# A change to a kernel

A Trainium2 kernel in raw Bass. Each change is traced through the code before it is run; then its result is given, and at the end why.

## The inputs

From the reference program:

~~~python
D_MODEL = 2048
BATCH = 1
SEQ = 256
DEPTH = 1
CHUNK = 64
D_MIX = D_MODEL
D_A = D_MIX // 2
D_B = D_MIX - D_A
GROUP_DIM = 64
N_GROUPS_A = D_A // GROUP_DIM
N_GROUPS_B = D_B // GROUP_DIM
CONV_A_WIDTH = 3
CONV_B_WIDTH = 31
D_IN = 3 * D_A + 2 * D_B
D_FF = 4 * D_MODEL
EPS = 1e-6
DEPTH_2 = 2
N_A_LAYERS = DEPTH_2 // 2
N_B_LAYERS = DEPTH_2 - N_A_LAYERS
RMS_EPS = 1e-6
E_A = D_MODEL
POOL_WINDOWS = (2, 4, 8, 16)
N_POOL_GROUPS = len(POOL_WINDOWS)
POOL_GROUP_DIM = E_A // N_POOL_GROUPS
HEAD_DIM = 128
HEADS_PER_GROUP = D_MODEL // HEAD_DIM
DILATED_PAIRS = ((128, 1), (512, 4), (2048, 16))
N_DIL_GROUPS = len(DILATED_PAIRS)
E_B = HEADS_PER_GROUP * HEAD_DIM
ROPE_THETA = 10000.0
NEG_INF = -1e30
_drawn_inputs = setup_inputs
def setup_inputs(seed=0):
    out = dict(first_inputs(seed))
    for name, value in second_inputs(seed + 1).items():
        if name != "x":
            out[name + "_2"] = value
    return out
def setup_inputs(seed=0):
    import zlib
    import numpy as np
    out = dict(_drawn_inputs(seed))
    spreads = {}
    factors = {'conv_b_bias': 2.733,
     'ln_b_gain': 5.51,
     'ln_b_bias': 6.906,
     'mix_post_gain': 3.548,
     'mlp_pre_gain': 4.074,
     'mlp_post_gain': 4.588,
     'norm_kv_2': 4.753,
     'norm_b_2': 4.571}
    for name, (base, spread) in spreads.items():
        noise = np.random.default_rng([zlib.crc32(name.encode()), seed]).standard_normal(out[name].shape)
        drawn = base * np.exp(spread * noise) if base else spread * noise
        out[name] = __import__('jax').numpy.asarray(drawn.astype(out[name].dtype))
    for name, factor in factors.items():
        out[name] = (out[name] * factor).astype(out[name].dtype)
    return out
~~~

## The kernel

This version passes the check below. Parts that the changes do not touch are left out, as marked.

~~~python
from contextlib import ExitStack
import numpy as np
import concourse.bass as bass
from concourse import mybir
from concourse.alu_op_type import AluOpType as ALU
F32 = mybir.dt.float32
F32R = mybir.dt.float32r
ACT = mybir.ActivationFunctionType
AX_X = mybir.AxisListType.X
P = 128
TOKENS = 256
HALVES = TOKENS // P
D = 2048
# ... lines 14 to 32 left out
SPLIT_SLOTS = 8
NARROW = 256
WIDE = 512
# ... lines 36 to 38 left out
PIECES = [slice(c, c + WIDE) for c in range(0, D, WIDE)]
# ... lines 40 to 61 left out
    def inc(self, *events, by=1):
        self.count += by
        for event in events:
            self.values[event] = self.count
        return self.sem, by
    def at(self, event):
        return self.sem, self.values[event] if self.counted else 1
# ... lines 69 to 94 left out
class Job:
    def __init__(self, weight, first_tile, tiles, c0, wide):
# ... lines 97 to 102 left out
        for k in range(first_tile, first_tile + tiles, self.per_unit):
            rows = weight[k * P:(k + self.per_unit) * P, c0:c0 + width]
            self.units.append((rows.rearrange("(k p) n -> p k n", p=P), self.per_unit))
# ... lines 106 to 108 left out
def build(nc, t, out):
    ctx = ExitStack()
    with ctx:
# ... lines 112 to 114 left out
        def signal(name):
            signals.append(Signal(ctx.enter_context(nc.semaphore(name))))
            return signals[-1]
# ... lines 118 to 122 left out
        resid = sb("resid", [P, HALVES, D])
        wide_rows = sb("wide_rows", [P, HALVES, D])
# ... lines 125 to 139 left out
        scratch = sb("scratch", [P, 4096 + P])
        partial = sb("partial", [P, 2, BANK])
        value = sb("value", [P, 2, BANK])
        banks = ctx.enter_context(nc.psum_tensor("job_banks", [P, 4, BANK], F32))
        aux = ctx.enter_context(nc.psum_tensor("aux_banks", [P, 4, BANK], F32))
        raw_ready = [signal(f"raw_ready{i}") for i in range(RAW_SLOTS)]
        vectors_ready = signal("vectors_ready")
        const_ready = signal("const_ready")
        gains_ready = signal("gains_ready")
        ident_ready = signal("ident_ready")
        x_ready = [signal(f"x_ready{i}") for i in range(HALVES)]
        row_ready = [signal(f"row_ready{i}") for i in range(2)]
        spilled = [signal(f"residual_spilled{i}") for i in range(HALVES)]
        reloaded = signal("residual_reloaded")
        stored = signal("output_stored")
        unit_used = signal("unit_used")
        rows_turned = signal("rows_turned")
        gains_turned = signal("gains_turned")
        features_turned = signal("features_turned")
        averaged = signal("averaged")
        scored = signal("scored")
        weights_turned = signal("weights_turned")
        attended = signal("attended")
        high_done = signal("high_done")
        x_high = signal("x_high")
        part_copied = signal("part_copied")
        squared = signal("squared")
        kept = signal("kept")
        conv_begun = signal("conv_begun")
        tapped = signal("tapped")
        normed = signal("normed")
        gains_kept = signal("gains_kept")
        finished = signal("finished")
        squashed = signal("squashed")
        gate_scaled = signal("gate_scaled")
        centred_squared = signal("centred_squared")
        deviation = signal("deviation")
        exped = signal("exped")
        weighed = signal("weighed")
        pt_copied = signal("pt_copied")
        low_done = signal("low_done")
        x_low = signal("x_low")
        gathered = signal("gathered")
        taken = signal("taken")
        consts_made = signal("consts_made")
# ... lines 185 to 190 stand in the diff
        conv_b_done = signal("conv_b_done")
        conv_a_done = signal("conv_a_done")
        layer_normed = signal("layer_normed")
        product = signal("product")
        residual_added = signal("residual_added")
        pooled = signal("pooled")
        rotated = signal("rotated")
        softened = signal("softened")
        half_made = signal("half_made")
        rstd_made = signal("rstd_made")
        w_in, w_out, w_up, w_down = t["w_in"][0], t["w_out"][0], t["w_up"][0], t["w_down"][0]
        w_in_a, w_grp, w_out_a = t["w_in_a_2"][0], t["w_grp_a_2"][0], t["w_out_a_2"][0]
        w_k, w_v, w_in_b, w_out_b = t["w_k_2"], t["w_v_2"], t["w_in_b_2"][0], t["w_out_b_2"][0]
        def narrow_jobs(weight, tiles, c0, width):
            return [Job(weight, 0, tiles, c, False) for c in range(c0, c0 + width, NARROW)]
        def wide_jobs(weight, first_tile=0, tiles=KT):
            return [Job(weight, first_tile, tiles, c, True) for c in range(0, D, WIDE)]
        pairs = D_A // NARROW
        parts_in = [narrow_jobs(w_in, KT, i * D_A, D_A) for i in range(5)]
        mix_b = [j for i in range(pairs) for j in (parts_in[4][i], parts_in[3][i])]
        mix_a = [j for i in range(pairs) for j in (parts_in[1][i], parts_in[2][i], parts_in[0][i])]
        begun = [Job(w_out, 0, TILES_A, c * WIDE, True) for c in range(EARLY)]
        ended = [Job(w_out, TILES_A, TILES_A, c * WIDE, True) for c in range(EARLY)]
        proj = wide_jobs(w_out)[EARLY:]
        up = [narrow_jobs(w_up, KT, s * SUPER, SUPER) for s in range(SUPERS)]
        down = [wide_jobs(w_down, s * Z_TILES, Z_TILES) for s in range(SUPERS)]
        pool_u = narrow_jobs(w_in_a, KT, 0, D)
        pool_gate = narrow_jobs(w_in_a, KT, D, D)
        group_dim = D // N_POOL
        tiles_g = group_dim // P
        jobs_g = group_dim // NARROW
        grp = [narrow_jobs(w_grp[g], tiles_g, 0, group_dim) for g in range(N_POOL)]
        group_jobs = [j for g in grp for j in g]
        gates_and_groups = [("gate", 0, pool_gate[0])]
        for i in range(1, len(pool_gate)):
            gates_and_groups += [("gate", i, pool_gate[i]), ("group", i - 1, group_jobs[i - 1])]
        gates_and_groups.append(("group", len(group_jobs) - 1, group_jobs[-1]))
        proj_a = wide_jobs(w_out_a)
        keys = narrow_jobs(w_k, KT, 0, D)
        vals = wide_jobs(w_v)
        batches = D // NARROW
        by_group = [narrow_jobs(w_in_b, KT, g * D, D) for g in range(GROUPS)]
        queries = [[by_group[g][b] for g in range(GROUPS)] for b in range(batches)]
        gates = narrow_jobs(w_in_b, KT, GROUPS * D, D)
        proj_b = wide_jobs(w_out_b)
# ... lines 236 to 279 left out
        rows = [scratch[:, 0:D], scratch[:, D:2 * D]]
# ... lines 281 to 290 left out
        conv = wide_rows[:, 0, :].rearrange("p (j n) -> p j n", j=TILES_A)
        squares = wide_rows[:, 1, :].rearrange("p (j n) -> p j n", j=TILES_A)
# ... lines 293 to 298 left out
        silu_gate = wide_rows[:, :, :].rearrange("p h (j n) -> p (h j) n", n=TOKENS)
        key_t = resid[:, :, :].rearrange("p h (j n) -> p (h j) n", n=TOKENS)
# ... lines 301 to 344 left out
            n = 3 * (k - 1) + op
            return n * CONV_UNITS // CONV_OPS > max(n - 1, 0) * CONV_UNITS // CONV_OPS
        def convolve_pauses():
            for k in range(1, TAPS_OUT + 1):
                for op in range(3):
                    if pauses_before(k, op):
                        yield
            yield
        def sync(e):
            issued = 0
            def loads(upto):
                nonlocal issued
                while issued <= min(upto, total - 1):
                    n, slot = issued, issued % RAW_SLOTS
                    src, k = units[n]
                    dst = raw[:, slot, :].rearrange("p (k n) -> p k n", k=k)
                    if n >= RAW_SLOTS:
                        e.wait_ge(*low_done.at(n - RAW_SLOTS))
                    e.dma_start(dst, src).then_inc(*raw_ready[slot].inc(n, by=16))
                    issued += 1
            def through(job):
                loads(job.last + SPLIT_SLOTS + RAW_SLOTS - 1)
            def load_row(i, name, src):
                e.dma_start(rows[i], src.partition_broadcast(P)).then_inc(*row_ready[i].inc(name, by=16))
            x_in = t["x"][0].rearrange("(h p) n -> p h n", p=P)
            e.dma_start(resid[:, 0, :], x_in[:, 0, :]).then_inc(*x_ready[0].inc("x", by=16))
            load_row(0, "mix_pre", t["mix_pre_gain"][0])
            loads(RAW_SLOTS - 1)
            e.dma_start(resid[:, 1, :], x_in[:, 1, :]).then_inc(*x_ready[1].inc("x", by=16))
            loads(SPLIT_SLOTS - 1)
            small = [(staging[ROW_CONV_B:ROW_CONV_B + CONV_B, :], t["conv_b_w"][0]),
                     (staging[ROW_CONV_A:ROW_CONV_A + CONV_A, :], t["conv_a_w"][0]),
                     (staging[ROW_BIAS_B:ROW_BIAS_B + 1, :], t["conv_b_bias"]),
                     (staging[ROW_LN_GAIN:ROW_LN_GAIN + 1, :], t["ln_b_gain"]),
                     (staging[ROW_LN_BIAS:ROW_LN_BIAS + 1, :], t["ln_b_bias"]),
                     (staging[ROW_SCALE:ROW_SCALE + 2, :], t["scale_a_2"][0].rearrange("(a n) -> a n", a=2))]
            for dst, src in small:
                e.dma_start(dst, src).then_inc(*vectors_ready.inc("vectors", by=16))
            loads(SPLIT_SLOTS + RAW_SLOTS - 2)
            through(begun[-1])
            e.wait_ge(*x_low.at(("y_a", pairs - 1)))
            e.wait_ge(*x_low.at(("y_b", pairs - 1)))
            load_row(0, "mix_post", t["mix_post_gain"][0])
            load_row(1, "mlp_pre", t["mlp_pre_gain"][0])
            through(proj[-1])
# ... lines 390 to 396 stand in the diff
                             (counts[:, :, :], t["c_counts"])):
                e.dma_start(dst, src).then_inc(*const_ready.inc("consts", by=16))
            through(grp[0][-1])
            e.wait_ge(*x_low.at(("pooled", N_POOL - 1)))
            for i, src in enumerate((t["norm_kv_2"], t["norm_b_2"][0])):
                e.dma_start(gain_rows[i * KT:(i + 1) * KT, :], src.rearrange("(a n) -> a n", a=KT)).then_inc(
                    *gains_ready.inc("gains", by=16))
            through(grp[-1][-1])
            through(proj_a[-1])
            for i in range(HALVES):
                e.wait_ge(*squared.at(("x_a", len(proj_a) - 1, i)))
                e.dma_start(resid_dram[:, i, :], resid[:, i, :]).then_inc(*spilled[i].inc("x", by=16))
            through(gates[-2])
            e.wait_ge(*scored.at((HEADS - 1, 1)))
            load_row(0, "norm_f", t["norm_f_2"])
            for i in range(HALVES):
                e.wait_ge(*spilled[i].at("x"))
            e.dma_start(resid[:, :, :], resid_dram).then_inc(*reloaded.inc("x", by=16))
            through(proj_b[-1])
            for half in range(HALVES):
                for c in (2, 0, 3, 1):
                    cols = PIECES[c]
                    e.wait_ge(*(finished if c < 2 else row_scaled).at(("final", half, c)))
                    e.dma_start(out_v[:, half, cols], wide_rows[:, half, cols]).then_inc(*stored.inc("out", by=16))
            e.wait_ge(*stored.at("out"))
        def tensor(e):
            aside = Aside()
            seen = set()
            def x_there(event):
                if event is not None and event not in seen:
                    seen.add(event)
                    e.wait_ge(*x_low.at(event))
            def bank_free(job, part):
                if job.before[part] is not None:
                    before, its = job.before[part]
                    freed, event = before.freed[its]
                    e.wait_ge(*freed.at(event))
            def direct_unit(job, buf, first, u, comes):
                n = job.at + u
                s = n % SPLIT_SLOTS
                wh = high[:, s, :].rearrange("p (k n) -> p k n", n=NARROW)
                wl = low[:, s, :].rearrange("p (k n) -> p k n", n=NARROW)
                o, x = of_job(job), bufs[buf]
                e.wait_ge(*low_done.at(n))
                if u == 0:
                    bank_free(job, 0)
                for k in range(job.per_unit):
# ... lines 444 to 447 left out
                    for f in range(2):
                        cols = slice(f * P, (f + 1) * P)
                        e.matmul(o[:, f, :], wh[:, k, cols], xh, start=kt == 0 and f == 0, stop=False)
                        e.matmul(o[:, f, :], wh[:, k, cols], xl, start=False, stop=False)
                        made = e.matmul(o[:, f, :], wl[:, k, cols], xh, start=False,
# ... lines 453 to 491 left out
            def narrow_by_half(two, buf, comes, between, after=None):
# ... lines 493 to 499 left out
                for job in two:
# ... lines 501 to 503 left out
                    if after is not None and job is two[0]:
                        after()
# ... lines 506 to 537 left out
                first_pass(two, "a", by_four(name), last)
                run_all(turns)
                second_pass(two, "a", by_four(name), soon + last)
            def wide_unit(job, buf, first, u, half, opens, closes, comes):
                n = job.at + u
                s = n % SPLIT_SLOTS
                wh = high[:, s, :].rearrange("p (k n) -> p k n", n=WIDE)
                wl = low[:, s, :].rearrange("p (k n) -> p k n", n=WIDE)
                o, x = bank_at(2 * job.pair + half), bufs[buf]
                toks = slice(half * P, (half + 1) * P)
                if opens and u == 0:
                    bank_free(job, half)
                if half == 0:
                    e.wait_ge(*low_done.at(n))
                for k in range(job.per_unit):
                    kt = u * job.per_unit + k
                    x_there(comes(first + kt, half))
                    xh, xl = x[:, first + kt, 0, toks], x[:, first + kt, 1, toks]
                    e.matmul(o, xh, wh[:, k, :], start=opens and kt == 0, stop=False)
                    e.matmul(o, xh, wl[:, k, :], start=False, stop=False)
                    made = e.matmul(o, xl, wh[:, k, :], start=False, stop=closes and kt == job.tiles - 1)
                return made
            def wide(job, buf, comes, first=0, opens=True, closes=True):
                for u in range(job.count):
                    made = wide_unit(job, buf, first, u, 0, opens, closes, comes)
                    if u == job.count - 1:
                        made.then_inc(*unit_used.inc(("half", job.id)))
                    made = wide_unit(job, buf, first, u, 1, opens, closes, comes)
                    made.then_inc(*unit_used.inc(job.at + u))
                    aside.step()
            def wide_by_half(jobs, buf, comes, first, after_first):
                for half in range(HALVES):
                    for job in jobs:
                        for u in range(job.count):
                            made = wide_unit(job, buf, first, u, half, True, True, comes)
                            if half == 1:
                                made.then_inc(*unit_used.inc(job.at + u))
                                aside.step()
                            elif u == job.count - 1:
                                made.then_inc(*unit_used.inc(("half", job.id)))
                    if half == 0:
                        aside.begin(after_first())
            def turned(name, half, pause, each=1, before=None):
                for _ in range(pause):
# ... lines 582 to 588 stand in the diff
                        k = c * (WIDE // P) + i
                        made = e.transpose(aux[:, c, i * P:(i + 1) * P], n[:, k * P:(k + 1) * P], ident[:, :])
                    made.then_inc(*rows_turned.inc((name, half, c)))
                    if pause and (c + 1) % each == 0:
                        yield
            def by_four(name):
                return lambda k, h: (name, h, k // 4)
            e.wait_ge(*ident_ready.at("ident"))
            run_all(turned("mix", 0, 1))
            def features():
                e.wait_ge(*vectors_ready.at("vectors"))
                x_there(("mix", 1, 3))
                for j in range(TILES_A):
                    made = e.transpose(aux[:, 3, j * ROWS:(j + 1) * ROWS], staging[:, j * P:(j + 1) * P],
                                       ident[0:ROWS, 0:ROWS])
                made.then_inc(*features_turned.inc("features"))
            def mean_of(name, src, bank):
                e.wait_ge(*layer_normed.at(("summed", name)))
                e.matmul(aux[:, bank, 0:TOKENS], mean_ones[:, :], src, start=True, stop=True).then_inc(
                    *averaged.inc(name))
            def layer_norm():
                for _ in range(4):
                    yield
                e.wait_ge(*consts_made.at("ones"))
                mean_of("mean", squares[:, TILES_A - 1, :], 0)
                for _ in range(4):
                    yield
                mean_of("square", squares[:, 0, :], 1)
                yield
                yield
                for _ in range(pairs):
                    yield
            aside.begin(turned("mix", 1, 7, 4, ("mix", 0)))
            narrow_by_half(mix_b[0:2], "a", by_four("mix"), aside.finish, features)
            aside.add(convolve_pauses())
            for i in range(1, pairs):
                narrow(mix_b[2 * i], "a", by_four("mix"))
                narrow(mix_b[2 * i + 1], "a", by_four("mix"))
                aside.add(convolve_pauses())
            aside.add(layer_norm())
            for job in mix_a:
                narrow(job, "a", by_four("mix"))
            def mixed_comes(k, h):
                return ("y_a", k // 2) if k < TILES_A else ("y_b", (k - TILES_A) // 2)
# ... lines 633 to 697 left out
            def attend(head):
# ... lines 699 to 726 left out
                cols = slice(head * P, (head + 1) * P)
# ... lines 728 to 730 left out
                e.matmul(aux[:, 3, 0:TOKENS], wide_rows[:, 0, cols], pt_buf[:, 0:2 * P], start=True, stop=False)
                made = e.matmul(aux[:, 3, P:2 * P], wide_rows[:, 1, cols], pt_buf[:, 2 * P:3 * P],
# ... lines 733 to 757 left out
        def scalar(e):
# ... lines 759 to 790 left out
            def turned(name, half, buf, pause, each=1, free=None):
                for _ in range(pause):
                    yield
                for c in range(len(PIECES)):
# ... lines 795 to 806 left out
            def squares_of_x(half, pieces):
                e.wait_ge(*x_ready[half].at("x"))
                for c, cols in tuple(enumerate(PIECES))[pieces]:
                    squares_of([("mix", half, c)], half, c, resid[:, half, cols], wide_rows[:, half, cols])
# ... lines 811 to 922 left out
            def sums_of_squares(name, half):
                n, h = wide_rows[:, half, :], resid[:, half, :]
                for c, cols in enumerate(PIECES):
                    e.wait_ge(*residual_added.at((name, half, c)))
                    squares_of([(name, half, c)], half, c, h[:, cols], n[:, cols])
            after = proj[0].at + SPLIT_SLOTS
            square_last(0)
            highs(after + 3)
            e.wait_ge(*unit_used.at(mix_a[-1].last))
            for c in range(len(PIECES)):
                turned_piece("up", 0, c)
            square_last(1)
            highs(after + 4)
            for c in range(len(PIECES)):
                turned_piece("up", 1, c)
            highs(after + 5)
# ... lines 939 to 945 left out
            def take_down(s, c, half):
                job, dst = down[s][c], wide_rows[:, half, PIECES[c]]
# ... lines 948 to 957 left out
            highs(after + 6)
# ... lines 959 to 978 left out
            after = down[s][2].at + SPLIT_SLOTS
            take_down(s, 2, 0)
            take_down(s, 3, 0)
            highs(after)
            sums_of_squares("pool", 0)
            highs(after + 1)
            take_down(s, 2, 1)
            highs(after + 3)
# ... lines 987 to 989 left out
            highs(after + 4)
# ... lines 991 to 994 left out
            for c in range(len(PIECES)):
                turned_piece("pool", 1, c)
            highs(after + 6)
# ... lines 998 to 1032 left out
            def take_added(name, c, half):
                e.wait_ge(*taken.at((order_of(name)[c].id, half)))
                part_there(half)
                squares_of([(name, c, half)], half, c, resid[:, half, PIECES[c]], partial[:, half, :])
# ... lines 1037 to 1050 left out
            def first_keys():
                yield
                yield
                for c in range(len(PIECES)):
# ... lines 1055 to 1079 left out
            for c in range(1, len(PIECES)):
                split_keys(1, c)
            def keep_vals(c):
                job = vals[c]
                for half in range(HALVES):
# ... lines 1085 to 1087 left out
                    e.activation(wide_rows[:, half, PIECES[c]], banks[:, 2 * job.pair + half, :],
# ... lines 1089 to 1163 left out
            def final_norm(half):
                e.wait_ge(*rstd_made.at(("final", half)))
                for c in range(2):
                    n = wide_rows[:, half, PIECES[c]]
# ... lines 1168 to 1179 left out
        def vector(e):
# ... lines 1181 to 1183 left out
            def lows(upto):
                nonlocal lows_made
                while lows_made <= min(upto, total - 1):
                    n, r, s = lows_made, lows_made % RAW_SLOTS, lows_made % SPLIT_SLOTS
                    e.wait_ge(*high_done.at(n))
                    e.tensor_tensor(low[:, s, :], raw[:, r, :], high[:, s, :].bitcast(F32),
                                    ALU.subtract).then_inc(*low_done.inc(n))
                    lows_made += 1
            def freed(n):
                aside.step()
                lows(n + SPLIT_SLOTS)
# ... lines 1195 to 1204 left out
            def split(event, buf, kts, halves, src, scale=1.0):
# ... lines 1206 to 1209 left out
                else:
                    e.scalar_tensor_tensor(lo, src, scale, hi.bitcast(F32), ALU.mult, ALU.subtract).then_inc(
                        *x_low.inc(event))
            def mean_squares(name, half, summed):
                e.wait_ge(*squared.at(summed))
                e.wait_ge(*consts_made.at("summand"))
                e.tensor_reduce(sumsq[:, half, 7:8], sumsq[:, half, 0:len(PIECES) + 1], AX_X, ALU.add).then_inc(
                    *mean_square.inc((name, half)))
            def scale_rows(name, half, row, gain):
                h, n = resid[:, half, :], wide_rows[:, half, :]
                e.wait_ge(*rstd_made.at((name, half)))
                e.wait_ge(*row_ready[row].at(gain))
                for c, cols in enumerate(PIECES):
                    e.scalar_tensor_tensor(n[:, cols], h[:, cols], rstd[:, half:half + 1], rows[row][:, cols],
                                           ALU.mult, ALU.mult).then_inc(*row_scaled.inc((name, half, c)))
            def turned(name, half, buf, pause, each=1):
                for _ in range(pause):
                    yield
                for c in range(len(PIECES)):
# ... lines 1229 to 1232 left out
            e.memset(sumsq[:, :, len(PIECES):len(PIECES) + 1], EPS).then_inc(*consts_made.inc("summand"))
# ... lines 1234 to 1236 left out
            for c in (2, 3):
                x = resid[:, 0, PIECES[c]]
                e.tensor_tensor_reduce(wide_rows[:, 0, PIECES[c]], x, x, 1.0 / D, 0.0, ALU.mult, ALU.add,
# ... lines 1240 to 1243 left out
            for n, _ in enumerate(turned("mix", 0, "a", 1)):
                lows(min(n, RAW_SLOTS - 1))
            mean_squares("mix", 1, ("mix", 1, 3))
            scale_rows("mix", 1, 0, "mix_pre")
            lows(RAW_SLOTS)
            run_all(turned("mix", 1, "a", 0))
            def convolve(i):
                two = slice(2 * i, 2 * i + 2)
                for k in range(1, TAPS_OUT + 1):
                    for f in range(2):
# ... lines 1254 to 1260 left out
                        e.scalar_tensor_tensor(conv[:, j, :], gpad[:, j, k:k + TOKENS], column(ROW_CONV_B + k, j),
                                               conv[:, j, :], ALU.mult, ALU.add).then_inc(*conv_b_done.inc((j, k)))
# ... lines 1263 to 1272 left out
            def layer_norm():
# ... lines 1274 to 1298 left out
                def scale_normed(i):
                    two = slice(2 * i, 2 * i + 2)
                    e.tensor_tensor(conv[:, two, :], conv[:, two, :], inv_twice, ALU.mult).then_inc(
                        *layer_normed.inc(("scaled", i)))
                def gate_normed(i):
                    two = slice(2 * i, 2 * i + 2)
                    e.wait_ge(*squashed.at(("y_b", i)))
                    e.scalar_tensor_tensor(squares[:, two, :], squares[:, two, :], 1.0, conv[:, two, :],
                                           ALU.add, ALU.mult).then_inc(*product.inc(("y_b", i)))
# ... lines 1308 to 1318 left out
            for i in range(pairs):
                gate, val = mix_b[2 * i:2 * i + 2]
                units_of(gate)
                if i == 0:
                    e.wait_ge(*features_turned.at("features"))
                    f = aux[:, 3, 0:TILES_A * ROWS].rearrange("p (a b) -> p a b", a=TILES_A)
                    for lo, hi, scale in ((ROW_CONV_B, ROW_CONV_A, 0.5), (ROW_CONV_A, ROW_SCALE, 1.0),
                                          (ROW_SCALE, ROWS, 0.5)):
                        e.tensor_scalar(feature[:, :, lo:hi], f[:, :, lo:hi], scale, None, ALU.mult).then_inc(
                            *features_made.inc("features"))
                    e.wait_ge(*row_scaled.at(("mix", 1, 3)))
# ... lines 1330 to 1341 left out
                e.scalar_tensor_tensor(gpad[:, 2 * i:2 * i + 2, CONV_B - 1:], gate_tanh, 1.0, of_job(val),
                                       ALU.add, ALU.mult).then_inc(*g_made.inc(i))
                aside.add(convolve(i))
            aside.add(layer_norm())
            def convolve_a(i):
                for k in range(1, CONV_A):
                    for f in range(2):
# ... lines 1349 to 1353 left out
                        e.scalar_tensor_tensor(conv3[:, f, :], cvpad[:, f, k:k + TOKENS],
                                               column(ROW_CONV_A + k, j), conv3[:, f, :],
                                               ALU.mult, ALU.add).then_inc(*conv_a_done.inc((j, k)))
            for i in range(pairs):
# ... lines 1358 to 1362 left out
                e.tensor_tensor(cvpad[:, :, CONV_A - 1:], cvpad[:, :, CONV_A - 1:], of_job(v_job),
                                ALU.mult).then_inc(*product.inc(("cv", i)))
# ... lines 1365 to 1371 left out
                e.tensor_tensor(conv3, of_job(b_job), conv3, ALU.mult).then_inc(*product.inc(("y_a", i)))
                e.wait_ge(*product.at(("y_a", i)))
                split(("y_a", i), "b", slice(2 * i, 2 * i + 2), BOTH, conv3)
            freed(mix_a[-1].last)
            for job in begun:
                units_of(job)
            aside.finish()
            def take_normed(c, job, half):
                e.wait_ge(*unit_used.at(("half", job.id) if half == 0 else job.last))
                if c == 0 and half == 0:
                    e.wait_ge(*row_ready[0].at("mix_post"))
                    e.wait_ge(*x_high.at(("y_b", pairs - 1)))
                e.tensor_tensor(wide_rows[:, half, PIECES[c]], bank_at(2 * job.pair + half), rows[0][:, PIECES[c]],
                                ALU.mult).then_inc(*taken.inc((job.id, half)))
            for c, job in enumerate(ended):
                units_of(job)
                take_normed(c, job, 0)
                take_normed(c, job, 1)
            def add_normed(name, half, summed, meanwhile, last=None):
                n, h = wide_rows[:, half, :], resid[:, half, :]
                mean_squares((name, "post"), half, summed)
                meanwhile()
                e.wait_ge(*rstd_made.at(((name, "post"), half)))
                for c, cols in enumerate(PIECES):
                    own = n[:, cols] if last is None or c < 3 else last
                    e.scalar_tensor_tensor(h[:, cols], own, rstd[:, half:half + 1], h[:, cols],
                                           ALU.mult, ALU.add).then_inc(*residual_added.inc((name, half, c)))
            def turned_piece(name, half, c):
                split((name, half, c), "a", four(c), (half,), aux[:, c, :].rearrange("p (k n) -> p k n", n=P))
            def norm_last_rows(name, gain, after):
                scale_rows(name, 1, 1, gain)
                turned_piece(name, 1, 0)
                lows(after + 1)
                turned_piece(name, 1, 1)
                lows(after + 2)
                turned_piece(name, 1, 2)
                turned_piece(name, 1, 3)
            after = proj[0].at + SPLIT_SLOTS
            def post_norm(half):
                job = proj[0]
                mean_squares(("up", "post"), half, ("o", 3, half))
                e.tensor_tensor(wide_rows[:, half, PIECES[3]], bank_at(2 * job.pair + half), rows[0][:, PIECES[3]],
                                ALU.mult).then_inc(*taken.inc((job.id, half)))
                e.wait_ge(*taken.at((job.id, half)))
                e.wait_ge(*row_ready[1].at("mlp_pre"))
                e.wait_ge(*rstd_made.at((("up", "post"), half)))
            def next_rows(half, c):
# ... lines 1419 to 1427 stand in the diff
            lows(after)
            for c in range(len(PIECES)):
                turned_piece("up", 0, c)
            lows(after + 1)
# ... lines 1432 to 1443 stand in the diff
                gather(job)
                v = value_of(job)
                e.wait_ge(*gathered.at((job.id, 0)))
                e.scalar_tensor_tensor(v, v, 0.0, v, ALU.max, ALU.mult).then_inc(*product.inc(("z", s, c)))
                e.wait_ge(*product.at(("z", s, c)))
                split(("z", s, c), "b", slice(k, k + 2), BOTH, v)
                value_free[job.pair] = (x_low, ("z", s, c))
            def add_down(s, c, half):
                job, dst = down[s][c], wide_rows[:, half, PIECES[c]]
                if s > 0:
                    e.wait_ge(*unit_used.at(("half", job.id) if half == 0 else job.last))
                    before = down[s - 1][c]
                    freed, event = before.freed[half]
                    e.wait_ge(*freed.at(event))
                    e.scalar_tensor_tensor(dst, banks[:, 2 * job.pair + half, :], inv_square[:, half:half + 1], dst,
                                           ALU.mult, ALU.add).then_inc(*taken.inc((job.id, half)))
            def scale_down(s, c, half):
                dst = wide_rows[:, half, PIECES[c]]
                if s == SUPERS - 1:
                    e.wait_ge(*squared.at(("down", half, c)))
                    e.wait_ge(*row_ready[0].at("mlp_post"))
                    e.tensor_tensor(dst, dst, rows[0][:, PIECES[c]], ALU.mult).then_inc(
                        *product.inc(("down", half, c)))
            def take_down(s, c, half):
                add_down(s, c, half)
                scale_down(s, c, half)
            lows(after + 6)
            take_up(0, 0)
            units_of(up[0][0])
            for c in range(1, len(up[0])):
                units_of(up[0][c])
                take_up(0, c)
                if c > 1:
                    half = c - 2
                    mean_squares("up", half, ("up", half, 3))
                    e.wait_ge(*mean_square.at(("up", half)))
                    e.reciprocal(inv_square[:, half:half + 1], sumsq[:, half, 7:8]).then_inc(
                        *inv_square_made.inc(half))
            for s in range(1, SUPERS):
                for c, job in enumerate(up[s]):
                    units_of(job)
                    take_up(s, c)
                for c, job in enumerate(down[s - 1]):
                    units_of(job)
                    take_down(s - 1, c, 0)
# ... lines 1489 to 1494 left out
            after = down[s][2].at + SPLIT_SLOTS
# ... lines 1496 to 1499 left out
            lows(after)
# ... lines 1501 to 1507 left out
            e.tensor_tensor(value[:, 1, :], wide_rows[:, 1, PIECES[3]], rows[0][:, PIECES[3]], ALU.mult).then_inc(
# ... lines 1509 to 1514 left out
            norm_last_rows("pool", "norm_a", after)
            def window_means(g, window):
# ... lines 1517 to 1530 left out
                e.scalar_tensor_tensor(other[:, :, late], src[:, :, late], 1.0 / window, u_buf[:, :, late],
                                       ALU.mult, ALU.subtract).then_inc(*pooled.inc(("late", g)))
                e.wait_ge(*const_ready.at("consts"))
                divisors = counts[:, g, :].unsqueeze(1).to_broadcast([P, tiles_g, POOL_PAD])
                e.tensor_tensor(other[:, :, soon], src[:, :, soon], divisors, ALU.mult).then_inc(
# ... lines 1536 to 1541 left out
            lows(after + 6)
            for i, job in enumerate(pool_u):
                if i > 0:
                    units_of(job)
                else:
                    e.wait_ge(*row_scaled.at(("pool", 1, 3)))
# ... lines 1548 to 1557 left out
            for kind, i, job in gates_and_groups:
                units_of(job)
                if kind == "group":
# ... lines 1561 to 1564 left out
                    e.tensor_tensor(y, of_job(job), y, ALU.mult).then_inc(*product.inc(("grp", i)))
# ... lines 1566 to 1573 left out
                e.scalar_tensor_tensor(dst, dst, 1.0, value_of(job), ALU.add, ALU.mult).then_inc(
                    *product.inc(("pool_gate", i)))
                value_free[job.pair] = (product, ("pool_gate", i))
            def take_added(job, c, half):
                h = resid[:, half, PIECES[c]]
                e.wait_ge(*unit_used.at(("half", job.id) if half == 0 else job.last))
                e.tensor_tensor(h, h, banks[:, 2 * job.pair + half, :], ALU.add).then_inc(*taken.inc((job.id, half)))
            def split_gained(name, half, c, buf, first):
                e.wait_ge(*x_high.at((name, half, c)))
                e.wait_ge(*gains_kept.at("gains"))
                for k in range(4 * c, 4 * c + 4):
                    hi, lo = parts_of_x(buf, slice(k, k + 1), (half,))
                    made = e.scalar_tensor_tensor(lo, turned_tile(k), gain_columns[:, first + k:first + k + 1],
                                                  hi.bitcast(F32), ALU.mult, ALU.subtract)
# ... lines 1588 to 1592 left out
            def scale_keys(half):
                e.wait_ge(*rstd_made.at(("keys", half)))
                for c, cols in enumerate(PIECES):
                    e.tensor_scalar(wide_rows[:, half, cols], resid[:, half, cols], rstd[:, half:half + 1], None,
                                    ALU.mult).then_inc(*row_scaled.inc(("keys", half, c)))
            def first_keys():
# ... lines 1599 to 1603 left out
                for c in range(len(PIECES)):
# ... lines 1605 to 1629 left out
            def rotate(event, job, dst):
                v, part = value_of(job), part_of(job)
                e.wait_ge(*gathered.at((job.id, 0)))
                e.tensor_tensor(part, v, cos, ALU.mult).then_inc(*rotated.inc((event, "cos")))
                e.tensor_tensor(dst[0:mid], v[mid:P], sin[mid:P], ALU.mult).then_inc(*rotated.inc((event, "a")))
                e.tensor_tensor(dst[mid:P], v[0:mid], sin[0:mid], ALU.mult).then_inc(*rotated.inc((event, "b")))
# ... lines 1636 to 1653 left out
            def attend(head):
# ... lines 1655 to 1657 left out
                for half in range(HALVES):
# ... lines 1659 to 1662 left out
                    e.scalar_tensor_tensor(weights_of(half), scores_of(half), SCORE_SCALE, mask,
                                           ALU.mult, ALU.add).then_inc(
# ... lines 1665 to 1669 left out
                    e.tensor_scalar(st[:, 1:2], st[:, 0:1], -1.0, None, ALU.mult).then_inc(
# ... lines 1671 to 1699 left out
            def gated(i):
# ... lines 1701 to 1703 left out
                e.scalar_tensor_tensor(v, part, 1.0, v, ALU.add, ALU.mult).then_inc(*product.inc(("silu", i)))
# ... lines 1705 to 1709 left out
                e.tensor_tensor(v, v, part, ALU.mult).then_inc(*product.inc(("gate", i)))
                e.wait_ge(*product.at(("gate", i)))
                split(("gate", i), "a", k, BOTH, v, 0.5)
                value_free[job.pair] = (x_low, ("gate", i))
            for i, job in enumerate(gates):
                for n in range(job.at, job.last + 1):
                    freed(n)
                    if n == job.at + 1 and i > 0:
                        gated(i - 1)
                while heads_done < 2 * (i + 1):
                    aside.step()
                gather(job)
                if i == len(gates) - 2:
                    aside.finish()
            gated(len(gates) - 1)
            def take_gained(c, half):
                cols = PIECES[c]
                take_added(proj_b[c], c, half)
                e.wait_ge(*taken.at((proj_b[c].id, half)))
                e.tensor_tensor(wide_rows[:, half, cols], resid[:, half, cols], rows[0][:, cols], ALU.mult).then_inc(
                    *product.inc(("final", half, c)))
            def final_norm(half):
                mean_squares("final", half, ("x_b", 3, half))
                e.wait_ge(*rstd_made.at(("final", half)))
                for c in (2, 3):
                    n = wide_rows[:, half, PIECES[c]]
                    e.wait_ge(*product.at(("final", half, c)))
                    e.tensor_scalar(n, n, rstd[:, half:half + 1], None, ALU.mult).then_inc(
                        *row_scaled.inc(("final", half, c)))
            e.wait_ge(*reloaded.at("x"))
            e.wait_ge(*row_ready[0].at("norm_f"))
            e.wait_ge(*attended.at(HEADS - 1))
            for c, job in enumerate(proj_b[:-1]):
                units_of(job)
                take_gained(c, 0)
                take_gained(c, 1)
            take_gained(3, 0)
            final_norm(0)
            units_of(proj_b[-1])
            take_gained(3, 1)
            final_norm(1)
        def gpsimd(e):
            e.memset(minus_half[:, :], -0.5).then_inc(*half_made.inc("half"))
            e.wait_ge(*half_made.at("half"))
            for name, half in (("mix", 0), ("mix", 1), (("up", "post"), 0), (("up", "post"), 1),
                               (("pool", "post"), 0), ("pool", 0), (("pool", "post"), 1), ("pool", 1),
                               ("keys", 0), ("keys", 1), ("final", 0), ("final", 1)):
# ... lines 1757 to 1762 stand in the diff
            s.count, s.counted = 0, True
        block = ctx.enter_context(nc.Block())
        block.sync(sync)
        block.scalar(scalar)
        block.vector(vector)
        block.gpsimd(gpsimd)
        block.tensor(tensor)
_INS = ["x", "mix_pre_gain", "w_in", "conv_a_w", "conv_b_w", "conv_b_bias", "ln_b_gain", "ln_b_bias", "w_out",
        "mix_post_gain", "mlp_pre_gain", "w_up", "w_down", "mlp_post_gain", "norm_a_2", "w_in_a_2", "w_grp_a_2",
        "scale_a_2", "w_out_a_2", "norm_kv_2", "w_k_2", "w_v_2", "norm_b_2", "w_in_b_2", "w_out_b_2", "norm_f_2"]
def shape_constants():
    f = np.float32
    inv_freq = (f(1.0) / (f(10000.0) ** (np.arange(0, P, 2, dtype=f) / f(P)))).astype(f)
    ang = np.arange(TOKENS, dtype=f)[:, None] * inv_freq[None, :]
    cos, sin = np.cos(ang).astype(f), np.sin(ang).astype(f)
    rope = np.stack([np.concatenate([cos.T, cos.T]), np.concatenate([sin.T, -sin.T])], axis=1)
    q = np.arange(P)[:, None]
    k = np.arange(P)[None, :]
    masks = np.zeros((P, 2, GROUPS, P), f)
    for b, shift in enumerate((P, 0)):
        back = q + shift - k
        for g, d in enumerate(DILATIONS):
            seen = (back >= 0) & (back % d == 0) & (back <= REACH * d)
            masks[:, b, g, :] = np.where(seen, 0.0, MASKED)
    counts = np.zeros((P, len(POOL_WINDOWS), POOL_PAD), f)
    for g, w in enumerate(POOL_WINDOWS):
        counts[:, g, :] = f(1.0) / np.minimum(np.arange(1, POOL_PAD + 1), w).astype(f)
    return {"c_ident": np.eye(P, dtype=f), "c_rope": np.ascontiguousarray(rope),
            "c_masks": masks.transpose(0, 2, 1, 3).reshape(P, 2, GROUPS * P).astype(mybir.dt.np(mybir.dt.bfloat16)), "c_counts": counts}
def kernel(**inputs):
    import concourse.bacc as bacc
    from concourse.bass_utils import run_bass_kernel_spmd
    nc = bacc.Bacc("TRN2", target_bir_lowering=False, num_devices=1)
    arrays, tensors = {}, {}
    given = {name: np.ascontiguousarray(inputs[name]) for name in _INS}
    given.update(shape_constants())
    for name, a in given.items():
        arrays[f"in_{name}"] = a
        tensors[name] = nc.dram_tensor(f"in_{name}", a.shape, mybir.dt.from_np(a.dtype), kind="ExternalInput").ap()
    tensors["residual"] = nc.dram_tensor("residual", (TOKENS, D), F32).ap()
    out = nc.dram_tensor("out_0", (1, TOKENS, D), F32, kind="ExternalOutput").ap()
    build(nc, tensors, out)
    got = run_bass_kernel_spmd(nc, [arrays], core_ids=[0])
    return got.results[0]["out_0"]
~~~

## The check

Each version is built for the chip and then run in the instruction-level simulator with its race detector on. The run must end, and the outputs must be finite and agree with the reference within bounds. A version can fail by a data race, a semaphore race, a deadlock, NaN or inf, wrong values, a read of memory that it has not written, or a refusal by the build. The simulator fills memory that was never written with NaN and refuses most reads of bytes that still belong to an earlier tile. The race detector takes semaphore waits and drains, with what follows from them, as order. Queue order serves between TensorE's matmuls and transposes, except in the row-tile case below; on another engine it does not order a compute instruction's write after an earlier compute instruction's read, whatever the distance. It also counts as data races, when nothing orders them, two engines on one PSUM bank and 32-partition quadrant, reads included; two matmuls from different row tiles of one tiling mode into one bank and quadrant; and two Pool instructions in which different Q7 cores both read or both write the same 16 partitions, the cores being counted from each operand's start partition. A wait on an engine's compute instruction covers its earlier compute instructions. Most reads of SBUF or PSUM bytes last written under another tensor's name are refused, padding included.

## Change 1, to the kernel above

~~~diff
--- before.py
+++ after.py
@@ -185,6 +185,7 @@
         mean_square = signal("mean_square")
         inv_square_made = signal("inverse_mean_square_made")
         row_scaled = signal("row_scaled")
+        row_gained = signal("row_gained")
         features_made = signal("features_made")
         pads_made = signal("pads_made")
         g_made = signal("g_made")
@@ -390,7 +391,7 @@
             through(up[0][1])
             e.wait_ge(*taken.at((proj[-1].id, 1)))
             load_row(0, "mlp_post", t["mlp_post_gain"][0])
-            e.wait_ge(*row_scaled.at(("up", 1, 3)))
+            e.wait_ge(*row_gained.at(("up", 1, 3)))
             load_row(1, "norm_a", t["norm_a_2"][0])
             through(up[1][-1])
             for dst, src in ((rope[:, :, :], t["c_rope"]), (masks[:, :, :], t["c_masks"]),
@@ -582,7 +583,8 @@
                     yield
                 n = wide_rows[:, half, :]
                 for c in range(len(PIECES)):
-                    e.wait_ge(*row_scaled.at((name, half, c)))
+                    by_pool = name == "up" and (half, c) != (1, 0)
+                    e.wait_ge(*(row_gained if by_pool else row_scaled).at((name, half, c)))
                     if before is not None:
                         x_there((*before, c))
                     for i in range(WIDE // P):
@@ -1419,9 +1421,10 @@
                 n, h, cols = wide_rows[:, half, :], resid[:, half, :], PIECES[c]
                 e.scalar_tensor_tensor(h[:, cols], n[:, cols], rstd[:, half:half + 1], h[:, cols],
                                        ALU.mult, ALU.add).then_inc(*residual_added.inc(("up", half, c)))
-                e.wait_ge(*residual_added.at(("up", half, c)))
-                e.tensor_tensor(n[:, cols], h[:, cols], rows[1][:, cols], ALU.mult).then_inc(
-                    *row_scaled.inc(("up", half, c)))
+                if half == 1 and c == 0:
+                    e.wait_ge(*residual_added.at(("up", half, c)))
+                    e.tensor_tensor(n[:, cols], h[:, cols], rows[1][:, cols], ALU.mult).then_inc(
+                        *row_scaled.inc(("up", half, c)))
             post_norm(0)
             for c in range(len(PIECES)):
                 next_rows(0, c)
@@ -1432,12 +1435,13 @@
             post_norm(1)
             next_rows(1, 0)
             next_rows(1, 1)
+            next_rows(1, 2)
             turned_piece("up", 1, 0)
-            next_rows(1, 2)
+            next_rows(1, 3)
             turned_piece("up", 1, 1)
-            next_rows(1, 3)
+            lows(after + 2)
             turned_piece("up", 1, 2)
-            lows(after + 2)
+            lows(after + 3)
             turned_piece("up", 1, 3)
             def take_up(s, c):
                 job, k = up[s][c], (s % 2) * Z_TILES + 2 * c
@@ -1757,6 +1761,13 @@
                 e.wait_ge(*mean_square.at((name, half)))
                 e.tensor_tensor(rstd[:, half:half + 1], sumsq[:, half, 7:8], minus_half[:, 0:1], ALU.pow).then_inc(
                     *rstd_made.inc((name, half)))
+                if name == ("up", "post"):
+                    e.wait_ge(*row_ready[1].at("mlp_pre"))
+                    for c in range(half, len(PIECES)):
+                        cols = PIECES[c]
+                        e.wait_ge(*residual_added.at(("up", half, c)))
+                        e.tensor_tensor(wide_rows[:, half, cols], resid[:, half, cols], rows[1][:, cols],
+                                        ALU.mult).then_inc(*row_gained.inc(("up", half, c)))
         for program in (sync, tensor, scalar, vector, gpsimd):
             program(Counting())
         for s in signals:
~~~

### Trace

1. Hunks in order.
- A new semaphore `row_gained` is allocated.
- Sync's gate for `load_row(1, "norm_a")` moves from `row_scaled` to `row_gained` at ("up",1,3).
- PE `turned` waits on `row_gained` for "up" except (1,0).
- DVE `next_rows` keeps its `rows[1]` multiply only for (1,0).
- DVE order in the second half changes: `next_rows(1,2)` and `next_rows(1,3)` come one place earlier, `lows(after + 2)` comes before piece 2, and `lows(after + 3)` is new before piece 3.
- Pool, after `rstd` of ("up","post"), writes `wide_rows[:, half, cols]` = `resid` * `rows[1]` for c in `range(half, 4)` and increments `row_gained`.

2. Do producers and consumers name the same events? Pool at half 0 makes (0,0), (0,1), (0,2), (0,3). At half 1, `range(1, 4)` makes (1,1), (1,2), (1,3), for a count of 7. PE uses `row_gained` for `(half, c) != (1, 0)`, exactly those seven. (1,0) still comes from DVE under `row_scaled`. Sync asks for (1,3), value 7. Values are recomputed in the counting pass, so the smaller `row_scaled` count moves with its waits. No printed wait still asks `row_scaled` for an "up" event. The omitted scalar and vector lines cannot be checked for one.

3. Can different increments meet one wait? `row_gained` rises only on Pool, in one program order, by 1. Each Pool instruction first waits for `residual_added`. GPSIMD cores all start at partition 0 in every operand, so core k always touches its own 16 partitions. The Trainium skill's warning about consecutive Pool instructions concerns a reader of another core's partitions. None of the multiplies reads a previous Pool output either: they read `resid` and `rows[1]`.

4. New Pool reads. `resid[:, half, cols]` is written by DVE in `next_rows`, and Pool waits on `residual_added.at(("up", half, c))` first. `rows[1]` is written by DMA, and Pool waits on `row_ready[1].at("mlp_pre")`, 16. Could the "norm_a" DMA raise that same semaphore under the wait? It is issued only after `row_gained` (1,3), which follows both Pool waits in Pool's program. Partial increments from two DMAs therefore cannot mix.

5. New Pool write against earlier readers and writers of `wide_rows`. DVE reads `n[:, cols]` in the same instruction that increments `residual_added`, so Pool's write comes after that read. The write of PIECES[3] by `post_norm` precedes the piece 3 add and was waited on through `taken`. Act's squaring of "o" pieces, which writes `partial` and not `wide_rows`, is ordered too: Pool waits `mean_square`, which DVE issues after `squared.at(("o",3,half))`. During `post_norm(1)` DVE writes half 1, while Pool may still be in half 0. These are disjoint bytes.

6. Does the "norm_a" load overwrite `rows[1]` while DVE's (1,0) multiply reads it? That multiply precedes `next_rows(1, 3)` on DVE. Pool's (1,3) waits for `residual_added` (1,3), and a wait on an engine's compute instruction covers its earlier compute instructions. So `row_gained` = 7 covers the DVE read, together with all seven Pool reads.

7. Later writers of what Pool touched. Act's `sums_of_squares` style writes to `wide_rows` and DVE's later updates of `resid` both need order after Pool. Piece (1,3) of DVE's `split` needs an `x_high` from Act, which follows `rows_turned`, which follows PE's wait on `row_gained`. That chain reaches the last Pool multiply before DVE leaves `turned_piece("up", 1, 3)`. `add_normed("pool", ...)` is far later. Act's lines 939 to 945 are not printed; they stand after Act's `turned_piece("up", 1, c)` loop, so any `wide_rows` write there is behind the same chain.

8. `rstd` reuse. DVE reads `rstd[:, half]` in `next_rows`. The next Pool write of that column is for ("pool","post"), after a `mean_square` that DVE issues later. Ordered.

9. Deadlock walk, half 0. Pool: `mean_square`, `rstd`, then `residual_added` (0,0) to (0,3). DVE after `post_norm(0)` runs `next_rows(0, c)` for all four with nothing between that needs Pool. PE turns (0,c) after `row_gained`; Act's highs follow, then DVE's pieces. Pool is then free for ("up","post"),1, so it cannot hold DVE's `rstd_made` wait in `post_norm(1)`.

10. Half 1. DVE issues adds 0, 1 and 2 plus the (1,0) multiply, then `turned_piece("up", 1, 0)`, whose source depends on `row_scaled` (1,0), already issued. Pool does (1,1) and (1,2) meanwhile. DVE issues add 3, then piece 1, which needs Pool (1,1), already fed. Piece 2 needs Pool (1,2), and piece 3 needs Pool (1,3), fed by the add 3 issued earlier. No cycle.

11. Does the added `lows(after + 3)` before piece 3 close a cycle? It waits `high_done.at(after + 3)`. Act runs `highs(after + 3)` right after `square_last(0)`, before even its "up",0 pieces, so it does not depend on DVE's half 1 pieces. Writing `low` slot (after+3)%8 needs the old unit used; the high part of that unit goes to the same slot number and is made behind that release, and `high_done` carries it, as for every other low. Raw slots: Act's `highs(after + 4)` precedes its half 1 pieces and needs an earlier low; `lows(after + 1)` stays where it was and `lows(after + 2)` only comes sooner. The later `lows(after + 6)` simply starts from a higher counter.

12. Did the DVE reorder remove a needed wait? The dropped `residual_added` wait before the multiply guarded only that multiply; it moves to Pool for seven pieces and stays for (1,0). The adds read and write separate columns.

13. Operand legality. Pool reads and writes SBUF fp32 only, with `resid`, `rows[1]` and `wide_rows` all SBUF, partitions 0 to 127, 512 columns. No PSUM operand appears. DVE and GpSimd contend for a shared SBUF port as an exclusive lock, which costs time, not correctness. One more semaphore is small against the 256 on the core, of which some are reserved; the total with omitted ones is about 60. Values are unchanged: one fp32 product of the same operands.

14. Weighing. The riskiest new access is Pool's write of `wide_rows` in place of rows DVE just read, closed by `e.wait_ge(*residual_added.at(("up", half, c)))`, with the reuse of `rows[1]` closed by `row_gained.at(("up", 1, 3))`. What remains is a possible unseen wait on an "up" event of `row_scaled`. The forecast is a pass.

Verdict before the run: it passes the check (chance of passing: 88 in 100).

### Result

The version passed the check. It also gave the right result on a Trainium2 chip.

## Why change 1 passed

A near version deadlocked:

~~~text
DeadlockException: Deadlock detected!
simulate(): machine quiescent with 50 timeline(s) still parked — deadlock:
  core 0 I-11123: parked on SemWait { wait: SyncWait { sync_type: semaphore, id: 148, ant_name: Some("row_scaled"), wait_mode: sem_ge_imm, wait_value: Some(30), wait_reg: None }, receive_overhead_ns: 29 }
  core 0 I-11
~~~

From that version to this one:

~~~diff
--- before.py
+++ after.py
@@ -186,4 +186,5 @@
         inv_square_made = signal("inverse_mean_square_made")
         row_scaled = signal("row_scaled")
+        row_gained = signal("row_gained")
         features_made = signal("features_made")
         pads_made = signal("pads_made")
@@ -391,5 +392,5 @@
             e.wait_ge(*taken.at((proj[-1].id, 1)))
             load_row(0, "mlp_post", t["mlp_post_gain"][0])
-            e.wait_ge(*row_scaled.at(("up", 1, 3)))
+            e.wait_ge(*row_gained.at(("up", 1, 3)))
             load_row(1, "norm_a", t["norm_a_2"][0])
             through(up[1][-1])
@@ -583,5 +584,6 @@
                 n = wide_rows[:, half, :]
                 for c in range(len(PIECES)):
-                    e.wait_ge(*row_scaled.at((name, half, c)))
+                    by_pool = name == "up" and (half, c) != (1, 0)
+                    e.wait_ge(*(row_gained if by_pool else row_scaled).at((name, half, c)))
                     if before is not None:
                         x_there((*before, c))
@@ -1766,5 +1768,5 @@
                         e.wait_ge(*residual_added.at(("up", half, c)))
                         e.tensor_tensor(wide_rows[:, half, cols], resid[:, half, cols], rows[1][:, cols],
-                                        ALU.mult).then_inc(*row_scaled.inc(("up", half, c)))
+                                        ALU.mult).then_inc(*row_gained.inc(("up", half, c)))
         for program in (sync, tensor, scalar, vector, gpsimd):
             program(Counting())
~~~

It could most easily have broken in the counting. The values come from `for program in (sync, tensor, scalar, vector, gpsimd):`, where `inc` does `self.count += by`. All increments of `vector` are therefore numbered before any of `gpsimd`. A signal raised by both engines gives the Pool events values above every Vector event.

The near version did that: Pool raised `row_scaled` for the seven "up" pieces. The Vector events on it are 8 for "mix", 1 for "up" (1,0), 8 for "pool", 8 for "keys" and 4 for "final", 29 in all. This takes the left-out half 0 rows of "mix" and "pool" as one per piece, and `scale_keys` as called for both halves. Pool's first event, ("up", 0, 0), then gets 30, which is the message's `wait_value: Some(30)`. The parked instruction is likely TensorE's wait in `turned`. Before it only the 8 "mix" increments and Pool's 4 for half 0 can arrive, 12 in all, and the later ones sit behind it.

Here Pool raises `row_gained` alone, through `.then_inc(*row_gained.inc(("up", half, c)))`, so its values run 1 to 7 in the order it issues. The test `by_pool = name == "up" and (half, c) != (1, 0)` sends TensorE to the matching signal, and the `norm_a` load waits for 7. The rule comes from the code. The message's 30 confirms it.

The trace in hindsight. The forecast was right. Steps 2 and 3 decided it: seven Pool events, (1,0) left on Vector, and `row_gained` raised "only on Pool, in one program order". Recounted, the events are 4 + 3 = 7. Neither step says that the counting pass numbers all of `vector` before `gpsimd`, which is why a shared signal would hang. One sentence of step 2 is false as written: "No printed wait still asks `row_scaled` for an "up" event." TensorE's `turned` still asks it for (1,0), as the same step says before; the sentence holds only for the seven moved events. Step 7 rested on left-out lines for the split's wait and for what Act writes after its half 1 pieces. Step 11 rested on left-out `highs` and an unprinted `RAW_SLOTS`. Step 13's "about 60" depends on `RAW_SLOTS` too. The pass settles the doubt about an unseen wait on a moved "up" event of `row_scaled`. The right result on the chip is reported separately.

To carry over. When part of a signal's increments moves to another engine in a kernel that numbers events by running the engine programs one after another, check that each signal is raised by one engine only, and that every waiter of a moved event names the new signal.
